# A change to a kernel

A Trainium2 kernel in Tile. Each change is traced through the code before it is run; then its result is given, and at the end why.

## The inputs

From the reference program:

~~~python
D_MODEL = 2048
BATCH = 1
SEQ = 1024
DEPTH = 1
D_MIX = D_MODEL
CONV_K = 4
S5_WIDTH = D_MIX // 4
S5_GROUP = 16
S5_NGROUPS = S5_WIDTH // S5_GROUP
S5_STATE = 64
S5_DT_MIN = 1e-3
S5_DT_MAX = 1e-1
ML_HEADS = 4
ML_DV = 192
ML_DQK = ML_DV // 2
ML_WIDTH = ML_HEADS * ML_DV
ML_QK_DIM = ML_HEADS * ML_DQK
ML_CHUNK = 64
SSD_WIDTH = D_MIX - S5_WIDTH - ML_WIDTH
SSD_HEADDIM = 64
SSD_HEADS = SSD_WIDTH // SSD_HEADDIM
SSD_GROUPS = 4
SSD_RATIO = SSD_HEADS // SSD_GROUPS
SSD_STATE = 128
SSD_CHUNK = 128
SSD_CONV_DIM = SSD_WIDTH + 2 * SSD_GROUPS * SSD_STATE
SSD_DT_MIN = 1e-3
SSD_DT_MAX = 1e-1
IN_SIZES = (S5_WIDTH, S5_WIDTH,
            2 * ML_QK_DIM, ML_WIDTH,
            ML_HEADS, ML_HEADS, ML_WIDTH,
            ML_WIDTH,
            SSD_CONV_DIM, SSD_HEADS, SSD_WIDTH)
N_IN = sum(IN_SIZES)
DEEPNORM_ALPHA = (2.0 * DEPTH) ** 0.25
DEEPNORM_BETA = (8.0 * DEPTH) ** -0.25
EPS = 1e-5
kernel_name = 'hybrid_s5_mlstm_ssd_parallel_heads'
~~~

The reference program's inputs, by name, type and shape:

~~~text
x: float32 [1, 1024, 2048]
w_in: float32 [1, 2048, 6676]
w_out: float32 [1, 2048, 2048]
ln_g: float32 [1, 2048]
ln_b: float32 [1, 2048]
s5_lambda_re: float32 [1, 32, 64]
s5_lambda_im: float32 [1, 32, 64]
s5_log_step: float32 [1, 32]
s5_b_re: float32 [1, 32, 64, 16]
s5_b_im: float32 [1, 32, 64, 16]
s5_c_re: float32 [1, 32, 16, 64]
s5_c_im: float32 [1, 32, 16, 64]
s5_d: float32 [1, 512]
s5_w_glu: float32 [1, 512, 512]
s5_b_glu: float32 [1, 512]
ml_conv_w: float32 [1, 4, 768]
ml_conv_b: float32 [1, 768]
ml_i_bias: float32 [1, 4]
ml_f_bias: float32 [1, 4]
ml_norm_g: float32 [1, 768]
ssd_conv_w: float32 [1, 4, 1792]
ssd_conv_b: float32 [1, 1792]
ssd_dt_bias: float32 [1, 12]
ssd_a_log: float32 [1, 12]
ssd_d: float32 [1, 12]
ssd_norm_g: float32 [1, 768]
~~~

## The kernel

This version passes the check below. Parts that the changes do not touch are left out, as marked.

~~~python
from contextlib import ExitStack
import concourse.bass as bass
import concourse.tile as tile
from concourse import mybir
from concourse.masks import make_identity
from concourse._compat import with_exitstack
F32 = mybir.dt.float32
F32R = mybir.dt.float32r
BF16 = mybir.dt.bfloat16
I32 = mybir.dt.int32
AF = mybir.ActivationFunctionType
ALU = mybir.AluOpType
PSUM = bass.MemoryType.PSUM
DRAM = bass.MemoryType.DRAM
P = 128
L = 1024
D = 2048
HT = 512
NK = 16
EPS = 1e-5
ALPHA = 2.0 ** 0.25
QSC = 96.0 ** -0.5
NEG = -1.0e30
_W = dict(ssd_conv_w=56, ssd_conv_b=14, ml_conv_w=24, ml_conv_b=6, ssd_d=6, ssd_norm_g=6, ml_norm_g=6, s5_b_glu=4, s5_lre=32, s5_lim=32, s5_lst=32)
_COLS, NCOL = {}, 0
# ... lines 26 to 29 left out
def hybrid_trunk(ctx: ExitStack, tc: tile.TileContext, a: dict, out: bass.AP, dbg=None):
    nc = tc.nc
    pe, act, dve, pool, sync = nc.tensor, nc.scalar, nc.vector, nc.gpsimd, nc.sync
    cp = ctx.enter_context(tc.tile_pool(name="cp", bufs=1))
    xp = ctx.enter_context(tc.tile_pool(name="xp", bufs=8))
    wp = ctx.enter_context(tc.tile_pool(name="wp", bufs=3))
    gp = ctx.enter_context(tc.tile_pool(name="gp", bufs=34))
    sp = ctx.enter_context(tc.tile_pool(name="sp", bufs=2))
    pj = ctx.enter_context(tc.tile_pool(name="pj", bufs=4, space=PSUM))
    mx = ctx.enter_context(tc.tile_pool(name="mx", bufs=4, space=PSUM))
    dr = ctx.enter_context(tc.tile_pool(name="dr", bufs=1, space=DRAM))
    if dbg is not None:
        mixT = dbg
    else:
        mixT = dr.tile([D, L], F32, name="mixT", tag="mixT")
    def gt(name, shape=(P, HT), dtype=F32):
        return gp.tile(list(shape), dtype, name=name, tag="g")
    def pm(name):
        return mx.tile([P, HT], F32, name=name, tag="mx")
    ident = cp.tile([P, P], F32, name="ident")
    make_identity(nc, ident)
    identb = cp.tile([P, P], BF16, name="identb")
    pool.tensor_copy(out=identb, in_=ident)
    tri = cp.tile([P, P], F32, name="tri")
    pool.memset(tri, 1.0)
    pool.affine_select(out=tri, in_=tri, pattern=[[1, P]], compare_op=ALU.is_ge, fill=0.0, base=0, channel_multiplier=-1)
    maskb = cp.tile([P, P], BF16, name="maskb")
    pool.memset(maskb, 0.0)
    pool.affine_select(out=maskb, in_=maskb, pattern=[[1, P]], compare_op=ALU.is_ge, fill=NEG, base=0, channel_multiplier=-1)
    ones = cp.tile([P, P], F32, name="ones")
    pool.memset(ones, 1.0 / 768.0)
    sgn = cp.tile([P, 1], F32, name="sgn")
    pool.memset(sgn[0:64], 1.0)
    pool.memset(sgn[64:128], -1.0)
    def onehot(name, ncol, offs):
        t = cp.tile([P, ncol], F32, name=name + "_f")
        pool.memset(t, 0.0)
        for off in offs:
            pool.affine_select(out=t, in_=t, pattern=[[-1, ncol]], compare_op=ALU.not_equal, fill=1.0, base=-off, channel_multiplier=1)
        tr = cp.tile([P, ncol], F32R, name=name)
        act.copy(out=tr, in_=t)
        return tr
    cols = cp.tile([P, NCOL], F32, name="cols")
    act.dma_start(out=cols, in_=a["cols"])
    def col(nm, shape=None):
        o, w = _COLS[nm]
        v = cols[:, o:o + w]
        return v if shape is None else v.rearrange("p (x y) -> p x y", x=shape)
    gbias = cp.tile([P, 20], F32, name="gbias")
    act.dma_start(out=gbias, in_=a["gate_bias"].partition_broadcast(P))
    nega = cp.tile([P, 12], F32, name="nega")
    act.dma_start(out=nega, in_=a["ssd_a_log"].partition_broadcast(P))
    act.activation(out=nega, in_=nega, func=AF.Exp)
    dve.tensor_scalar_mul(nega, nega, -1.0)
    cw_s, cb_s = col("ssd_conv_w", 14), col("ssd_conv_b")
    cw_q, cb_q = col("ml_conv_w", 6), col("ml_conv_b")
    d_col, sg_col, mg_col = col("ssd_d"), col("ssd_norm_g"), col("ml_norm_g")
    bglu = col("s5_b_glu")
    oh_s = onehot("oh_s", 12, (0, 32))
    oh_a = onehot("oh_a", 4, (0, 32))
    oh_a2 = onehot("oh_a2", 4, (64, 96))
    halo_s = cp.tile([P, 14, 3], F32, name="halo_s")
    halo_q = cp.tile([P, 6, 3], F32, name="halo_q")
    pool.memset(halo_s, 0.0)
    pool.memset(halo_q, 0.0)
    st_s = cp.tile([P, 768], F32, name="st_s")
    st_m = cp.tile([96, 4, 193], F32, name="st_m")
    mcar = cp.tile([4, 1], F32, name="mcar")
    pool.memset(mcar, 0.0)
    rows_s = cp.tile([48, HT], F32R, name="rows_s")
    pool.memset(rows_s.bitcast(F32), 0.0)
    rows_m = cp.tile([P, HT], F32R, name="rows_m")
    pool.memset(rows_m.bitcast(F32), 0.0)
    vx = cp.tile([P, 4, 4, 193], F32, name="vx")
    pool.memset(vx[:, :, :, 192:193], 1.0)
    rho = cp.tile([P, 32], F32, name="rho")
    s5d = {}
    for nm in ("R", "O", "T0", "T1"):
        s5d[nm] = dr.tile([8, P, HT], F32, name="s5" + nm, tag="s5" + nm)
    s5d["K"] = dr.tile([240, HT], F32, name="s5K", tag="s5K")
    s5d["u"] = dr.tile([L, HT], F32, name="s5u", tag="s5u")
    s5d["z"] = dr.tile([HT, L], F32, name="s5z", tag="s5z")
    class Background:
        def __init__(self):
            self.q, self.acc = [], 0.0
        def add(self, gen, rate=1.0):
            self.q.append((gen, rate))
        def tick(self):
            if not self.q:
                return
            self.acc += self.q[0][1]
            while self.acc >= 1.0 and self.q:
                self.acc -= 1.0
                if next(self.q[0][0], self) is self:
                    self.q.pop(0)
        def drain(self):
            for g, _ in self.q:
                for _ in g:
                    pass
            self.q, self.acc = [], 0.0
    bg = Background()
    def split(raw, th, tl):
        act.copy(out=th, in_=raw)
        dve.tensor_sub(out=tl, in0=raw, in1=th.bitcast(F32))
    class Tokens:
        def __init__(self, src, nm):
            self.src, self.nm, self.h, self.l = src, nm, [], []
        def load(self, kk):
            assert kk == len(self.h)
            r = wp.tile([P, 2, HT], F32, name=f"{self.nm}r{kk}", tag="wr")
            sync.dma_start(out=r, in_=self.src(kk))
            th = xp.tile([P, 2, HT], F32R, name=f"{self.nm}h{kk}", tag="xh")
            tl = xp.tile([P, 2, HT], F32R, name=f"{self.nm}l{kk}", tag="xl")
            split(r, th, tl)
            self.h.append(th)
            self.l.append(tl)
    class Weights:
        def __init__(self):
            self.plan, self.ready, self.at = [], [], 0
        def emit(self):
            src, shape = self.plan[self.at]
            n = f"w{self.at}"
            self.at += 1
            r = wp.tile(list(shape), F32, name=n + "r", tag="wr")
            sync.dma_start(out=r, in_=src)
            th = wp.tile(list(shape), F32R, name=n + "h", tag="wh")
            tl = wp.tile(list(shape), F32R, name=n + "l", tag="wl")
            split(r, th, tl)
            self.ready.append((th, tl))
        def next(self, ahead=True):
            if not self.ready:
                self.emit()
            t = self.ready.pop(0)
            if ahead and not self.ready and self.at < len(self.plan):
                self.emit()
            return t
    W = Weights()
    def plan_c(t):
        W.plan += [(a["w_c"][t, u], (P, 8, P)) for u in range(2)]
    def plan_t(src, N):
        W.plan += [(src[u], (P, 2, N)) for u in range(8)]
    def proj_c(X, nm):
        ps = pj.tile([P, HT], F32, name=nm + "p", tag="pj")
        for u in range(2):
            wh, wl = W.next()
            for k in range(8):
                K = u * 8 + k
                x_h, x_l = X.h[K // 2][:, K % 2, :], X.l[K // 2][:, K % 2, :]
                pe.matmul(ps, lhsT=wh[:, k, :], rhs=x_h, start=(K == 0), stop=False)
                pe.matmul(ps, lhsT=wh[:, k, :], rhs=x_l, start=False, stop=False)
                pe.matmul(ps, lhsT=wl[:, k, :], rhs=x_h, start=False, stop=(K == 15))
            if u == 0:
                bg.tick()
        return ps
    def proj_t(X, N, nm, evac, toks=(0, 1, 2, 3), before=None, after=None):
        ps = {t: pj.tile([P, HT], F32, name=f"{nm}p{t}", tag="pj") for t in toks}
        for u in range(8):
            if before is not None:
                before(u)
            wh, wl = W.next()
            if u in (0, 7):
                order = [(t, k) for t in toks for k in range(2)]
            else:
                order = [(t, k) for k in range(2) for t in toks]
            for t, k in order:
                K = 2 * u + k
                s_h, s_l = X.h[u][:, k, t * P:(t + 1) * P], X.l[u][:, k, t * P:(t + 1) * P]
                o = ps[t][:, :N]
                pe.matmul(o, lhsT=s_h, rhs=wh[:, k, :], start=(K == 0), stop=False)
                pe.matmul(o, lhsT=s_h, rhs=wl[:, k, :], start=False, stop=False)
                pe.matmul(o, lhsT=s_l, rhs=wh[:, k, :], start=False, stop=(K == 15))
                if K == 15:
                    evac(t, ps[t])
            if after is not None:
                after(u)
            bg.tick()
    def conv(ps, halo, cw, cb, t, dest, nm):
        stg = sp.tile([P, 3 + HT], F32, name=nm + "st", tag="cst")
        act.copy(out=stg[:, 3:], in_=ps)
        pool.tensor_copy(out=stg[:, 0:3], in_=halo[:, t, :])
        pool.tensor_copy(out=halo[:, t, :], in_=stg[:, HT:HT + 3])
        c = gt(nm + "cv")
        dve.tensor_scalar(out=c, in0=stg[:, 0:HT], scalar1=cw[:, t, 0:1], scalar2=cb[:, t:t + 1], op0=ALU.mult, op1=ALU.add)
        for j in range(1, 4):
            dve.scalar_tensor_tensor(out=c, in0=stg[:, j:j + HT], scalar=cw[:, t, j:j + 1], in1=c, op0=ALU.mult, op1=ALU.add)
        act.activation(out=dest, in_=c, func=AF.Silu)
    def gates(h, G):
        n = f"gt{h}"
        V = G[:, :, 0:16]
        def s16(k):
            return sp.tile([P, 4, 16], F32, name=f"{n}{k}", tag=f"gs{k}", bufs=1)
        t, e, r, s, w, q = (s16(k) for k in "abcdef")
        dve.scalar_tensor_tensor(out=t, in0=V, scalar=-1.0, in1=V, op0=ALU.mult, op1=ALU.min)
        act.activation(out=e, in_=t, func=AF.Exp)
        dve.tensor_scalar_add(r, e, 2.0)
        dve.reciprocal(r, r)
        dve.tensor_mul(out=s, in0=e, in1=r)
        dve.tensor_mul(out=w, in0=s, in1=s)
        dve.tensor_scalar_mul(q, w, 1.0 / 15.0)
        for c in (13.0, 11.0, 9.0, 7.0, 5.0, 3.0):
            dve.scalar_tensor_tensor(out=q, in0=q, scalar=1.0 / c, in1=w, op0=ALU.add, op1=ALU.mult)
        dve.scalar_tensor_tensor(out=q, in0=q, scalar=1.0, in1=s, op0=ALU.add, op1=ALU.mult)
        dve.tensor_scalar_mul(q, q, 2.0)
        DT = sp.tile([P, 4, 12], F32, name=n + "DT", tag="DT")
        LC = sp.tile([P, 4, 16], F32, name=n + "LC", tag="LC")
        dve.scalar_tensor_tensor(out=DT, in0=G[:, :, 0:12], scalar=0.0, in1=q[:, :, 0:12], op0=ALU.max, op1=ALU.add)
        dve.scalar_tensor_tensor(out=LC[:, :, 12:16], in0=G[:, :, 12:16], scalar=0.0, in1=q[:, :, 12:16], op0=ALU.min, op1=ALU.subtract)
        dve.tensor_tensor(out=LC[:, :, 0:12], in0=DT, in1=nega.unsqueeze(1).to_broadcast([P, 4, 12]), op=ALU.mult)
        ps = pm(n + "cs")
        pe.matmul(ps[:, :64], lhsT=tri, rhs=LC.rearrange("p c k -> p (c k)"), start=True, stop=True)
        NC = sp.tile([P, 4, 16], F32, name=n + "NC", tag="NC")
        dve.tensor_scalar_mul(NC.rearrange("p c k -> p (c k)"), ps[:, :64], -1.0)
        return DT, LC, NC
    def ssd_rows(h, LC):
        ps = pm(f"sr{h}")
        for c in range(4):
            pe.matmul(ps[0:12, c * P:(c + 1) * P], lhsT=LC[:, c, 0:12], rhs=tri, start=True, stop=True)
        act.copy(out=rows_s[0:12, :], in_=ps[0:12, :])
        dve.tensor_sub(out=rows_s[32:44, :], in0=ps[0:12, :], in1=rows_s[0:12, :].bitcast(F32))
    def ssd_super(h, sgp, tiles, DT, NC, ys):
        n = f"s{h}{sgp}"
        xs, BT, CT = tiles[0:3], tiles[3:5], tiles[5:7]
# ... lines 252 to 256 left out
        def xt(cs):
            for c in cs:
                pt = pm(n + f"xt{c}")
                for t in range(3):
                    pe.transpose(pt[:, t * P:(t + 1) * P], xs[t][:, c * P:(c + 1) * P], ident)
                dtx[c] = gt(n + f"dx{c}", (P, 6, 64))
                dve.tensor_tensor(out=dtx[c], in0=pt[:, :384].rearrange("p (a b) -> p a b", b=64),
                                  in1=DT[:, c, 6 * sgp:6 * sgp + 6].unsqueeze(2).to_broadcast([P, 6, 64]), op=ALU.mult)
# ... lines 265 to 277 left out
        def sel(k):
            hd = 6 * sgp + k
            pb = pm(n + f"pb{k}")
            pe.matmul(pb, lhsT=oh_s[0:48, hd:hd + 1].to_broadcast([48, P]), rhs=rows_s, start=True, stop=True)
            Es[k] = gt(n + f"E{k}")
            act.activation(out=Es[k], in_=pb, func=AF.Exp)
            pbs[k] = pb
        def mask(k):
            hd, gg = 6 * sgp + k, k // 3
            pb = pbs.pop(k)
            pe.matmul(pb, lhsT=identb, rhs=maskb.unsqueeze(1).to_broadcast([P, 4, P]), start=False, stop=True, skip_group_check=True)
            Lm = gt(n + f"L{k}")
            for c in range(4):
                sl = slice(c * P, (c + 1) * P)
                act.activation(out=Lm[:, sl], in_=pb[:, sl], func=AF.Exp, bias=NC[:, c, hd:hd + 1])
            if k % 3 == 0:
                wdx[gg] = [gt(n + f"wd{gg}{i}", (P, 2, 3, 64)) for i in range(2)]
            for c in range(4):
                if h == 1 and c == 3:
                    continue
                pool.tensor_scalar_mul(wdx[gg][c // 2][:, c % 2, k % 3, :], dtx[c][:, k, :], Lm[:, c * P + 127:c * P + 128])
            Ms[k] = gt(n + f"M{k}")
            dve.tensor_tensor(out=Ms[k], in0=Lm, in1=cbs[gg], op=ALU.mult)
            Cs[k] = gt(n + f"C{k}")
            pool.tensor_tensor(out=Cs[k], in0=Es[k], in1=CT[gg], op=ALU.mult)
        def states(gg):
            g = 2 * sgp + gg
            car = st_s[:, g * 192:(g + 1) * 192]
            S = [None if h == 0 else car]
# ... lines 307 to 320 left out
        def ydiag(k):
            t, q0 = k // 2, 64 * (k % 2)
            if t not in yps:
                yps[t] = pm(n + f"y{t}")
            y = yps[t]
            for c in range(4):
                sl = slice(c * P, (c + 1) * P)
                pe.matmul(y[q0:q0 + 64, sl], lhsT=dtx[c][:, k, :], rhs=Ms[k][:, sl], start=(c == 0), stop=False, skip_group_check=True)
        def yoff(k):
            t, q0, gg = k // 2, 64 * (k % 2), k // 3
            y = yps[t]
            for c in range(4):
                if Ss[gg][c] is None:
                    continue
                sl = slice(c * P, (c + 1) * P)
                pe.matmul(y[q0:q0 + 64, sl], lhsT=Ss[gg][c][:, 64 * (k % 3):64 * (k % 3) + 64], rhs=Cs[k][:, sl], start=False, stop=True, skip_group_check=True)
        def evac(t, q0, q1):
            s = slice(q0, q1)
            dve.scalar_tensor_tensor(out=yt[t][s], in0=xs[t][s], scalar=d_col[s, 3 * sgp + t:3 * sgp + t + 1], in1=yps[t][s], op0=ALU.mult, op1=ALU.add)
# ... lines 340 to 391 left out
    def ssd_finish(h, yg):
# ... lines 393 to 401 left out
        ps = pm(f"ms{h}")
        pe.matmul(ps, lhsT=ones, rhs=sm, start=True, stop=True)
# ... lines 404 to 408 left out
        for t in range(6):
            dve.scalar_tensor_tensor(out=yg[t], in0=yg[t], scalar=sg_col[:, t:t + 1], in1=rs, op0=ALU.mult, op1=ALU.mult)
            sync.dma_start(out=mixT[1280 + t * P:1280 + (t + 1) * P, h * HT:(h + 1) * HT], in_=yg[t])
            if t % 2:
                yield
    def ml_gates(h, G, LC, NC, res):
        n = f"mg{h}"
        def rows(src, rhs, nm):
            ps = pm(n + nm)
            for c in range(4):
                pe.matmul(ps[0:4, c * P:(c + 1) * P], lhsT=src(c), rhs=rhs, start=True, stop=True)
            return ps
        lf = gt(n + "lf", (4, HT))
        act.copy(out=lf, in_=rows(lambda c: LC[:, c, 12:16], ident, "plf")[0:4, :])
        ir = gt(n + "ir", (4, HT))
        act.copy(out=ir, in_=rows(lambda c: G[:, c, 16:20], ident, "pir")[0:4, :])
        pb = rows(lambda c: LC[:, c, 12:16], tri, "pb")
        b = gt(n + "b", (4, HT))
        act.copy(out=b, in_=pb[0:4, :])
        m = gt(n + "m", (4, HT))
        dve.tensor_tensor_scan(out=m, data0=lf, data1=ir, initial=mcar, op0=ALU.add, op1=ALU.max)
        mst = sp.tile([4, 4], F32, name=n + "mst", tag="mst")
        pool.tensor_copy(out=mst[:, 0:1], in_=mcar)
        pool.tensor_copy(out=mst[:, 1:4], in_=m[:, P - 1:3 * P:P])
        pool.tensor_copy(out=mcar, in_=m[:, HT - 1:HT])
        A = gt(n + "A", (4, HT))
        dve.tensor_tensor(out=A, in0=b, in1=m, op=ALU.subtract)
        act.copy(out=rows_m[0:4, :], in_=A)
        A2 = gt(n + "A2", (4, HT))
        ms = mst.unsqueeze(2).to_broadcast([4, 4, P])
        dve.tensor_tensor(out=A2.rearrange("p (c k) -> p c k", k=P), in0=A.rearrange("p (c k) -> p c k", k=P), in1=ms, op=ALU.add)
        act.copy(out=rows_m[64:68, :], in_=A2)
        th = gt(n + "th", (4, HT))
        act.copy(out=th, in_=rows_m[0:4, :].bitcast(F32))
        dve.tensor_sub(out=rows_m[32:36, :], in0=A, in1=th)
        th2 = gt(n + "th2", (4, HT))
        act.copy(out=th2, in_=rows_m[64:68, :].bitcast(F32))
        dve.tensor_sub(out=rows_m[96:100, :], in0=A2, in1=th2)
        Bj = sp.tile([P, 4, 4], F32, name=n + "Bj", tag="mBj")
        dve.tensor_tensor(out=Bj, in0=G[:, :, 16:20], in1=NC[:, :, 12:16], op=ALU.add)
        yield
        yield
        mt = pm(n + "mt")
        for c in range(4):
            pe.transpose(mt[:, 4 * c:4 * c + 4], m[:, c * P:(c + 1) * P], ident[0:4, 0:4])
        em = sp.tile([P, 16], F32, name=n + "em", tag="mem")
        act.activation(out=em, in_=mt[:, 0:16], func=AF.Exp, scale=-1.0)
        res += [Bj, em]
    def relay(dst, src, t):
        r = t * P
        while r < (t + 1) * P:
            hd = r // 96
            e = min((hd + 1) * 96, (t + 1) * P)
            sync.dma_start(out=dst[hd][r - hd * 96:e - hd * 96, :], in_=src[r - t * P:e - t * P, :])
            r = e
    def ml_mix(h, qT, kT, Bj, em, res):
        n = f"m{h}"
        hm = [[None, None] for _ in range(4)]
        msq = sp.tile([P, 16], F32, name=n + "msq", tag="msq")
        dec = sp.tile([96, 4, 4], F32, name=n + "dec", tag="mdec")
        Dm, qs, Pm, wk = [None] * 4, [None] * 4, [None] * 4, [None] * 4
        def scores(hd):
            pb = pm(n + f"pb{hd}")
            pe.matmul(pb, lhsT=oh_a2[:, hd:hd + 1].to_broadcast([P, P]), rhs=rows_m, start=True, stop=True)
            E = gt(n + f"E{hd}", (96, HT))
            act.activation(out=E, in_=pb[0:96, :], func=AF.Exp)
            pd = pm(n + f"pd{hd}")
            pe.matmul(pd, lhsT=oh_a[:, hd:hd + 1].to_broadcast([P, P]), rhs=rows_m, start=True, stop=False)
            pe.matmul(pd, lhsT=identb, rhs=maskb.unsqueeze(1).to_broadcast([P, 4, P]), start=False, stop=True)
            Dm[hd] = gt(n + f"D{hd}")
            for c in range(4):
                sl = slice(c * P, (c + 1) * P)
                act.activation(out=Dm[hd][:, sl], in_=pd[:, sl], func=AF.Exp, bias=Bj[:, c, hd:hd + 1])
            qs[hd] = gt(n + f"qs{hd}", (96, HT))
            dve.scalar_tensor_tensor(out=qs[hd], in0=qT[hd], scalar=QSC, in1=E, op0=ALU.mult, op1=ALU.mult)
            pool.tensor_copy(out=dec[:, hd, :], in_=E[:, P - 1:HT:P])
        def weigh(hd):
# ... lines 486 to 521 left out
        for hd in range(1, 4):
# ... lines 523 to 532 left out
        den = sp.tile([P, 16], F32, name=n + "den", tag="mden")
# ... lines 534 to 536 left out
        nd = sp.tile([P, 16], F32, name=n + "nd", tag="mnd")
# ... lines 538 to 540 left out
        t1 = sp.tile([P, 16], F32, name=n + "t1", tag="mt1")
# ... lines 542 to 548 left out
    def ml_finish(h, hm):
        for t in range(6):
            pt = pm(f"mf{h}{t}")
            for c in range(4):
                pe.transpose(pt[:, c * P:(c + 1) * P], hm[c][t // 3].rearrange("p a b -> p (a b)")[:, (t % 3) * P:(t % 3 + 1) * P], ident)
            o = gt(f"mo{h}{t}")
            dve.tensor_scalar_mul(o, pt, mg_col[:, t:t + 1])
            sync.dma_start(out=mixT[HT + t * P:HT + (t + 1) * P, h * HT:(h + 1) * HT], in_=o)
            yield
    def s5_setup():
        cur = [None, HT, 0]
        def st(shape=(P, 32), dtype=F32):
            w = 1
            for x_ in shape[1:]:
# ... lines 563 to 572 left out
        mul, add, sub = ALU.mult, ALU.add, ALU.subtract
        MAGIC = 12582912.0
        def ts(o, i, s1, o1, s2=None, o2=None):
            if s2 is None:
                dve.tensor_scalar(out=o, in0=i, scalar1=s1, scalar2=None, op0=o1)
            else:
                dve.tensor_scalar(out=o, in0=i, scalar1=s1, scalar2=s2, op0=o1, op1=o2)
        def stt(o, i, s1, o1, j, o2):
            dve.scalar_tensor_tensor(out=o, in0=i, scalar=s1, in1=j, op0=o1, op1=o2)
        def tt(o, i, j, op, eng=dve):
            eng.tensor_tensor(out=o, in0=i, in1=j, op=op)
        def rnd(o, i, scale=1.0):
            ts(o, i, scale, mul, MAGIC, add)
            ts(o, o, MAGIC, sub)
# ... lines 587 to 602 left out
        def cmul(ore, oim, are, aim, bre, bim, t):
            tt(t[0], are, bre, mul)
            tt(t[1], aim, bim, mul)
            tt(t[2], are, bim, mul)
            tt(t[3], aim, bre, mul)
            tt(ore, t[0], t[1], sub)
            tt(oim, t[2], t[3], add)
        lre, lim, lst = col("s5_lre"), col("s5_lim"), col("s5_lst")
        b1, b2, c1, c2 = (gt("s5" + nm, (P, 32, 16)) for nm in ("b1", "b2", "c1", "c2"))
        for t_, nm in ((b1, "s5_b1"), (b2, "s5_b2"), (c1, "s5_c1"), (c2, "s5_c2")):
# ... lines 613 to 615 left out
        pool.affine_select(out=dd, in_=dd, pattern=[[0, 32], [-1, 16]], compare_op=ALU.is_equal, fill=0.0, base=-112, channel_multiplier=1)
# ... lines 617 to 629 left out
        th = st()
# ... lines 631 to 672 left out
        def pw(o0, o1, a0, a1, b):
            w = o1 - o0
            bb = lambda t_: t_[:, b:b + 1, :].to_broadcast([P, w, 32])
            cmul(pdr[:, o0:o1, :], pdi[:, o0:o1, :], pdr[:, a0:a1, :], pdi[:, a0:a1, :], bb(pdr), bb(pdi), [t_[:, 0:w, :] for t_ in tmp])
# ... lines 677 to 709 left out
        def norm(cr, ci, t):
            tt(t[0], cr, cr, mul)
            tt(t[1], ci, ci, mul)
            tt(t[0], t[0], t[1], add)
            ts(t[0], t[0], -0.5, mul, 1.5, add)
            tt(cr, cr, t[0], mul)
            tt(ci, ci, t[0], mul)
# ... lines 717 to 719 left out
        for _ in range(3):
# ... lines 721 to 733 left out
        def grow(cr, ci, k, w, by_r, by_i):
            dve.tensor_copy(out=mr, in_=by_r)
            dve.tensor_copy(out=mi, in_=by_i)
            norm(mr, mi, (q1, q2))
            m3 = lambda t_: t_.unsqueeze(1).to_broadcast([P, w, 32])
            cmul(cr[:, k:k + w, :], ci[:, k:k + w, :], cr[:, k - w:k, :], ci[:, k - w:k, :], m3(mr), m3(mi), [t_[:, 0:w, :] for t_ in tw])
# ... lines 740 to 795 left out
    def s5_batch(sb, gT, ctx_):
        n = f"s5m{sb}"
        bt, hf = sb // 2, sb % 2
        def ld(nm):
            t_ = gt(n + nm)
            sync.dma_start(out=t_, in_=s5d[nm][sb])
            return t_
        if hf == 0:
            ctx_["ub"] = sp.tile([P, 8, P], F32, name=n + "u", tag="s5u", bufs=1)
# ... lines 805 to 809 left out
        R = ld("R")
        yield
        ps = pm(n + "U")
        for g in range(4):
            pe.transpose(ps[:, g * P:(g + 1) * P], up[:, g * P:(g + 1) * P], ident)
        U = gt(n + "U")
        act.copy(out=U, in_=ps)
# ... lines 817 to 821 left out
        A = pm(n + "b")
# ... lines 823 to 825 left out
        act.copy(out=As[0:64], in_=A[64:128])
        act.copy(out=As[64:128], in_=A[0:64])
# ... lines 828 to 835 left out
        act.copy(out=ws[0:64], in_=w[64:128])
        act.copy(out=ws[64:128], in_=w[0:64])
        x1, x2, X = gt(n + "x1"), gt(n + "x2"), gt(n + "X", (P, 4, P))
# ... lines 839 to 843 left out
        O = ld("O")
        M = gt(n + "M", (P, 8, 64))
        K = s5d["K"]
# ... lines 847 to 850 left out
        ps = pm(n + "y")
# ... lines 852 to 857 left out
        Y = ctx_["Y"]
# ... lines 859 to 862 left out
        if hf == 1:
# ... lines 864 to 871 left out
            yield
    def s5_mix(gT):
        for b in range(4):
            gT.append([gt(f"gT{b}{h}") for h in range(2)])
        ctxs = [{} for _ in range(4)]
        gens = [s5_batch(sb, gT, ctxs[sb // 2]) for sb in range(8)]
        live, t = [], 0
        while gens or live:
            if gens and t % 2 == 0:
                live.append(gens.pop(0))
            live = [g for g in live if next(g, live) is not live]
            t += 1
            yield
    def glu(h, gT):
        gh, gl = [], []
        for k in range(4):
            th, tl = gt(f"ggh{h}{k}", dtype=F32R), gt(f"ggl{h}{k}", dtype=F32R)
            split(gT[k][h], th, tl)
            gh.append(th)
            gl.append(tl)
        for u in range(2):
            wh, wl = W.next()
            for nn in range(2):
                nb = 2 * u + nn
                ps = pj.tile([P, HT], F32, name=f"glu{h}{nb}", tag="pj")
                for k in range(4):
                    sl = slice(nn * P, nn * P + P)
                    pe.matmul(ps, lhsT=wh[:, k, sl], rhs=gh[k], start=(k == 0), stop=False)
                    pe.matmul(ps, lhsT=wh[:, k, sl], rhs=gl[k], start=False, stop=False)
                    pe.matmul(ps, lhsT=wl[:, k, sl], rhs=gh[k], start=False, stop=(k == 3))
                sg = gt(f"gsg{h}{nb}")
                act.activation(out=sg, in_=ps, func=AF.Sigmoid, bias=bglu[:, nb:nb + 1])
                sz = gt(f"gsz{h}{nb}")
                sync.dma_start(out=sz, in_=s5d["z"][nb * P:(nb + 1) * P, h * HT:(h + 1) * HT])
                dve.tensor_mul(out=sg, in0=sg, in1=gT[nb][h])
                pool.tensor_mul(out=sg, in0=sg, in1=sz)
                sync.dma_start(out=mixT[nb * P:(nb + 1) * P, h * HT:(h + 1) * HT], in_=sg)
            bg.tick()
    def sg_tiles(sgp):
        return [3 * sgp + i for i in range(3)] + [6 + 2 * sgp, 7 + 2 * sgp] + [10 + 2 * sgp, 11 + 2 * sgp]
# ... lines 912 to 928 left out
    for nb in (0, 1, 2, 3, 0, 1, 2, 3, 3):
        plan_t(a["w_out"][nb], HT)
    def half(h, X, Xn, pre, first):
        def ev_u(t, ps):
            u = gt(f"uo{h}{t}")
            act.copy(out=u, in_=ps)
            sync.dma_start(out=s5d["u"][h * HT + t * P:h * HT + (t + 1) * P, :], in_=u)
        proj_t(X, HT, f"su{h}", ev_u, before=first)
        gT = []
        if h == 1:
            bg.add(s5_mix(gT))
        for t in range(4):
            ps = proj_c(X, f"s5z{h}_{t}")
# ... lines 942 to 945 left out
        G = sp.tile([P, 4, 20], F32, name=f"G{h}", tag="G")
        def ev_a(t, ps):
            dve.tensor_tensor(out=G[:, t, :], in0=ps[:, 0:20], in1=gbias, op=ALU.add)
            act.copy(out=vx[:, t, 0:2, 0:192], in_=ps[:, 20:404].rearrange("p (a b) -> p a b", b=192))
        def ev_b(t, ps):
            act.copy(out=vx[:, t, 2:4, 0:192], in_=ps[:, 0:384].rearrange("p (a b) -> p a b", b=192))
        proj_t(X, 404, f"vga{h}", ev_a)
        DT, LC, NC = gates(h, G)
        proj_t(X, 384, f"vgb{h}", ev_b)
        ssd_rows(h, LC)
        yg, mlg = [], []
        def xbc(sgp):
            tiles = []
            for t in sg_tiles(sgp):
                ps = proj_c(X, f"xbc{h}_{t}")
                dst = gt(f"xc{h}_{t}")
                conv(ps, halo_s, cw_s, cb_s, t, dst, f"xb{h}{t}")
                tiles.append(dst)
                bg.tick()
            return tiles
        tiles = xbc(0)
        bg.drain()
        if h == 1:
            glu(0, gT)
            glu(1, gT)
        bg.add(ml_gates(h, G, LC, NC, mlg))
        bg.add(ssd_super(h, 0, tiles, DT, NC, yg), 1.5)
        tiles = xbc(1)
        bg.drain()
        bg.add(ssd_super(h, 1, tiles, DT, NC, yg), 1.5)
        qT = [gt(f"qT{h}{i}", (96, HT)) for i in range(4)]
# ... lines 977 to 997 left out
            def ev_o(t, ps):
                sg = gt(f"sgo{h}{p}{t}", (P, 384))
                act.activation(out=sg, in_=ps[:, 0:384], func=AF.Sigmoid)
                hg[t][p] = gt(f"hg{h}{p}{t}", (P, 2, 192))
                for q in range(2):
                    dve.scalar_tensor_tensor(out=hg[t][p][:, q, :], in0=hm[t][p][:, q, 0:192], scalar=s[:, 4 * t + 2 * p + q:4 * t + 2 * p + q + 1],
                                             in1=sg[:, q * 192:(q + 1) * 192], op0=ALU.mult, op1=ALU.mult)
            proj_t(X, 384, f"o{h}{p}", ev_o)
        for p in range(2):
            def ev_z(t, ps):
                sz = gt(f"mzs{h}{p}{t}", (P, 384))
                act.activation(out=sz, in_=ps[:, 0:384], func=AF.Silu)
                o = hg[t][p].rearrange("p a b -> p (a b)")
                dve.tensor_mul(out=o, in0=o, in1=sz)
            proj_t(X, 384, f"z{h}{p}", ev_z, after=Xn.load if p == 1 else None)
        bg.drain()
        bg.add(ml_finish(h, hg))
    lng, lnb = [], []
    def layer_norm(h, t, r, st):
        mv = sp.tile([P, 2], F32, name=f"mv{h}{t}", tag="mv")
        dve.bn_aggr(out=mv, in_=st[t])
        rs = sp.tile([P, 2], F32, name=f"lrs{h}{t}", tag="lrs")
        dve.tensor_scalar_add(rs[:, 0:1], mv[:, 1:2], EPS)
        act.activation(out=rs[:, 0:1], in_=rs[:, 0:1], func=AF.Sqrt)
        dve.reciprocal(rs[:, 0:1], rs[:, 0:1])
        dve.scalar_tensor_tensor(out=rs[:, 1:2], in0=mv[:, 0:1], scalar=-1.0, in1=rs[:, 0:1], op0=ALU.mult, op1=ALU.mult)
        for nb in range(4):
            o = r[t][nb]
            act.activation(out=o, in_=o, func=AF.Identity, scale=rs[:, 0:1], bias=rs[:, 1:2])
            dve.tensor_mul(out=o, in0=o, in1=lng[nb])
            pool.tensor_add(out=o, in0=o, in1=lnb[nb])
            sync.dma_start(out=out[h * HT + t * P:h * HT + (t + 1) * P, nb * HT:(nb + 1) * HT], in_=o)
            if nb % 2:
                yield
    def outproj(h, X, Xn):
        r = [[None] * 4 for t in range(4)]
        st = [sp.tile([P, 4, 6], F32, name=f"bst{h}{t}", tag=f"bst{t}") for t in range(4)]
        for nb in range(4):
            def ev(t, ps):
                xn = gt(f"xn{h}{nb}{t}")
                sync.dma_start(out=xn, in_=a["x"][h * HT + t * P:h * HT + (t + 1) * P, nb * HT:(nb + 1) * HT])
                r[t][nb] = gt(f"r{h}{t}{nb}")
                dve.scalar_tensor_tensor(out=r[t][nb], in0=xn, scalar=ALPHA, in1=ps, op0=ALU.mult, op1=ALU.add)
                dve.bn_stats(out=st[t][:, nb, :], in_=r[t][nb])
            if h == 1 and nb == 3:
                proj_t(X, HT, f"op{h}{nb}a", ev, toks=(0, 1))
                bg.add(layer_norm(h, 0, r, st))
                bg.add(layer_norm(h, 1, r, st))
                proj_t(X, HT, f"op{h}{nb}b", ev, toks=(2, 3))
                bg.drain()
                for t in (2, 3):
                    for _ in layer_norm(h, t, r, st):
                        pass
            else:
                proj_t(X, HT, f"op{h}{nb}", ev, after=Xn.load if h == 0 and nb == 3 else None)
            if h == 0 and nb == 0:
                bg.drain()
# ... lines 1055 to 1059 left out
        if h == 0:
            for t in range(4):
                bg.add(layer_norm(h, t, r, st))
    mixsrc = lambda h: lambda kk: mixT[kk * 256:(kk + 1) * 256, h * HT:(h + 1) * HT].rearrange("(two p) n -> p two n", p=P)
    X = [Tokens(lambda kk, h=h: a["xT"][h, kk], f"x{h}") for h in range(2)] + [Tokens(mixsrc(h), f"y{h}") for h in range(2)]
    bg.add(s5_setup())
    half(0, X[0], X[1], None, X[0].load)
    half(1, X[1], X[2], None, None)
    outproj(0, X[2], X[3])
    outproj(1, X[3], None)
_OFF = dict(s5u=0, s5z=512, qk=1024, v=1792, i=2560, f=2564, o=2568, mz=3336, xbc=4104, dt=5896, sz=5908)
# ... lines 1071 to 1079 left out
    cols = [o["xbc"] + P * t for t in range(14)] + [o["qk"] + P * t for t in range(6)] + [o["sz"] + P * t for t in range(6)] + [o["s5z"] + P * t for t in range(4)]
    r["w_c"] = np.ascontiguousarray(np.stack([w[:, c:c + P].reshape(2, 8, P, P).transpose(0, 2, 1, 3) for c in cols]))
    def tm(m):
        return np.ascontiguousarray(m.reshape(8, 2, P, m.shape[1]).transpose(0, 2, 1, 3))
# ... lines 1084 to 1097 left out
    def dup(v):
        return np.concatenate([v.T, v.T], 0)
    def stack(u, v):
        return np.ascontiguousarray(np.concatenate([u, v], 1).transpose(1, 0, 2))
# ... lines 1102 to 1119 left out
_ORDER = ["x", "xT", "w_c", "w_vga", "w_t384", "w_s5u", "w_out", "w_glu", "gate_bias", "ssd_a_log", "cols",
          "s5_b1", "s5_b2", "s5_c1", "s5_c2", "s5_d", "ln_g", "ln_b"]
def kernel(**inputs):
# ... lines 1123 to 1130 left out
    for name in _ORDER:
        v = _np.ascontiguousarray(laid[name])
        arrays[f"in_{name}_dram"] = v
        args[name] = nc.dram_tensor(f"in_{name}_dram", v.shape, _mybir.dt.from_np(v.dtype), kind="ExternalInput").ap()
    o = nc.dram_tensor("out_0_dram", (L, D), F32, kind="ExternalOutput").ap()
# ... lines 1136 to 1140 left out
~~~

## The check

Each version is built for the chip and then run in the instruction-level simulator with its race detector on. The run must end, and the outputs must be finite and agree with the reference within bounds. A version can fail by a data race, a semaphore race, a deadlock, NaN or inf, wrong values, a read of memory that it has not written, or a refusal by the build. The simulator fills memory that was never written with NaN and refuses most reads of bytes that still belong to an earlier tile. Tile gives a tile its slot at its first write; tiles of one tag take their slots in the order in which the code first writes them, while other ready work may be reordered; a deadlock over slots is found when the kernel is built. The race detector takes semaphore waits and drains, with what follows from them, as order. Queue order serves between TensorE's matmuls and transposes, except in the row-tile case below; on another engine it does not order a compute instruction's write after an earlier compute instruction's read, whatever the distance. It also counts as data races, when nothing orders them, two engines on one PSUM bank and 32-partition quadrant, reads included; two matmuls from different row tiles of one tiling mode into one bank and quadrant; and two Pool instructions in which different Q7 cores both read or both write the same 16 partitions, the cores being counted from each operand's start partition. A wait on an engine's compute instruction covers its earlier compute instructions. Most reads of SBUF or PSUM bytes last written under another tensor's name are refused, padding included.

## Change 1, to the kernel above

~~~diff
--- before.py
+++ after.py
@@ -48,14 +48,11 @@
         return mx.tile([P, HT], F32, name=name, tag="mx")
     ident = cp.tile([P, P], F32, name="ident")
     make_identity(nc, ident)
-    identb = cp.tile([P, P], BF16, name="identb")
-    pool.tensor_copy(out=identb, in_=ident)
     tri = cp.tile([P, P], F32, name="tri")
     pool.memset(tri, 1.0)
     pool.affine_select(out=tri, in_=tri, pattern=[[1, P]], compare_op=ALU.is_ge, fill=0.0, base=0, channel_multiplier=-1)
-    maskb = cp.tile([P, P], BF16, name="maskb")
-    pool.memset(maskb, 0.0)
-    pool.affine_select(out=maskb, in_=maskb, pattern=[[1, P]], compare_op=ALU.is_ge, fill=NEG, base=0, channel_multiplier=-1)
+    def causal(t):
+        pool.affine_select(out=t, in_=t, pattern=[[0, 4], [1, P]], compare_op=ALU.is_ge, fill=0.0, base=0, channel_multiplier=-1)
     ones = cp.tile([P, P], F32, name="ones")
     pool.memset(ones, 1.0 / 768.0)
     sgn = cp.tile([P, 1], F32, name="sgn")
@@ -66,28 +63,30 @@
         pool.memset(t, 0.0)
         for off in offs:
             pool.affine_select(out=t, in_=t, pattern=[[-1, ncol]], compare_op=ALU.not_equal, fill=1.0, base=-off, channel_multiplier=1)
-        tr = cp.tile([P, ncol], F32R, name=name)
-        act.copy(out=tr, in_=t)
-        return tr
+        return t
     cols = cp.tile([P, NCOL], F32, name="cols")
-    act.dma_start(out=cols, in_=a["cols"])
     def col(nm, shape=None):
         o, w = _COLS[nm]
         v = cols[:, o:o + w]
         return v if shape is None else v.rearrange("p (x y) -> p x y", x=shape)
     gbias = cp.tile([P, 20], F32, name="gbias")
-    act.dma_start(out=gbias, in_=a["gate_bias"].partition_broadcast(P))
     nega = cp.tile([P, 12], F32, name="nega")
-    act.dma_start(out=nega, in_=a["ssd_a_log"].partition_broadcast(P))
-    act.activation(out=nega, in_=nega, func=AF.Exp)
-    dve.tensor_scalar_mul(nega, nega, -1.0)
     cw_s, cb_s = col("ssd_conv_w", 14), col("ssd_conv_b")
     cw_q, cb_q = col("ml_conv_w", 6), col("ml_conv_b")
     d_col, sg_col, mg_col = col("ssd_d"), col("ssd_norm_g"), col("ml_norm_g")
     bglu = col("s5_b_glu")
-    oh_s = onehot("oh_s", 12, (0, 32))
-    oh_a = onehot("oh_a", 4, (0, 32))
-    oh_a2 = onehot("oh_a2", 4, (64, 96))
+    oh_f = [onehot("oh_s", 12, (0, 32)), onehot("oh_a", 4, (0, 32)), onehot("oh_a2", 4, (64, 96))]
+    oh_s, oh_a, oh_a2 = (cp.tile([P, w], F32R, name=f"ohr{i}") for i, w in enumerate((12, 4, 4)))
+    def late_constants():
+        sync.dma_start(out=cols, in_=a["cols"])
+        sync.dma_start(out=gbias, in_=a["gate_bias"].partition_broadcast(P))
+        sync.dma_start(out=nega, in_=a["ssd_a_log"].partition_broadcast(P))
+        yield
+        for t, f in zip((oh_s, oh_a, oh_a2), oh_f):
+            act.copy(out=t, in_=f)
+        act.activation(out=nega, in_=nega, func=AF.Exp)
+        dve.tensor_scalar_mul(nega, nega, -1.0)
+        yield
     halo_s = cp.tile([P, 14, 3], F32, name="halo_s")
     halo_q = cp.tile([P, 6, 3], F32, name="halo_q")
     pool.memset(halo_s, 0.0)
@@ -132,15 +131,27 @@
         act.copy(out=th, in_=raw)
         dve.tensor_sub(out=tl, in0=raw, in1=th.bitcast(F32))
     class Tokens:
-        def __init__(self, src, nm):
-            self.src, self.nm, self.h, self.l = src, nm, [], []
+        def __init__(self, src, nm, early=False):
+            self.src, self.nm, self.h, self.l, self.early = src, nm, [], [], early
         def load(self, kk):
             assert kk == len(self.h)
+            if self.early:
+                self.load_early(kk)
+                return
             r = wp.tile([P, 2, HT], F32, name=f"{self.nm}r{kk}", tag="wr")
             sync.dma_start(out=r, in_=self.src(kk))
             th = xp.tile([P, 2, HT], F32R, name=f"{self.nm}h{kk}", tag="xh")
             tl = xp.tile([P, 2, HT], F32R, name=f"{self.nm}l{kk}", tag="xl")
             split(r, th, tl)
+            self.h.append(th)
+            self.l.append(tl)
+        def load_early(self, kk):
+            th = xp.tile([P, 2, HT], F32R, name=f"{self.nm}h{kk}", tag="xh")
+            tl = xp.tile([P, 2, HT], F32R, name=f"{self.nm}l{kk}", tag="xl")
+            for i in range(2):
+                r = gt(f"{self.nm}r{kk}{i}")
+                sync.dma_start(out=r, in_=self.src(kk)[:, i])
+                split(r, th[:, i], tl[:, i])
             self.h.append(th)
             self.l.append(tl)
     class Weights:
@@ -151,10 +162,15 @@
             n = f"w{self.at}"
             self.at += 1
             r = wp.tile(list(shape), F32, name=n + "r", tag="wr")
-            sync.dma_start(out=r, in_=src)
             th = wp.tile(list(shape), F32R, name=n + "h", tag="wh")
             tl = wp.tile(list(shape), F32R, name=n + "l", tag="wl")
-            split(r, th, tl)
+            if self.at == 1:
+                for i in range(2):
+                    sync.dma_start(out=r[:, i], in_=src[:, i])
+                    split(r[:, i], th[:, i], tl[:, i])
+            else:
+                sync.dma_start(out=r, in_=src)
+                split(r, th, tl)
             self.ready.append((th, tl))
         def next(self, ahead=True):
             if not self.ready:
@@ -181,6 +197,26 @@
             if u == 0:
                 bg.tick()
         return ps
+    def proj_pair(X, N, nm, evac, toks, lead=2):
+        ps = {t: pj.tile([P, HT], F32, name=f"{nm}p{t}", tag="pj") for t in toks}
+        units = []
+        for i in range(8 + lead):
+            if i < 8:
+                units.append(W.next())
+            for t, u in ((toks[0], i), (toks[1], i - lead)):
+                if not 0 <= u < 8:
+                    continue
+                wh, wl = units[u]
+                for k in range(2):
+                    s_h, s_l = X.h[u][:, k, t * P:(t + 1) * P], X.l[u][:, k, t * P:(t + 1) * P]
+                    o = ps[t][:, :N]
+                    K = 2 * u + k
+                    pe.matmul(o, lhsT=s_h, rhs=wh[:, k, :], start=(K == 0), stop=False)
+                    pe.matmul(o, lhsT=s_h, rhs=wl[:, k, :], start=False, stop=False)
+                    pe.matmul(o, lhsT=s_l, rhs=wh[:, k, :], start=False, stop=(K == 15))
+                if u == 7:
+                    evac(t, ps[t])
+            bg.tick()
     def proj_t(X, N, nm, evac, toks=(0, 1, 2, 3), before=None, after=None):
         ps = {t: pj.tile([P, HT], F32, name=f"{nm}p{t}", tag="pj") for t in toks}
         for u in range(8):
@@ -231,21 +267,34 @@
         dve.scalar_tensor_tensor(out=q, in0=q, scalar=1.0, in1=s, op0=ALU.add, op1=ALU.mult)
         dve.tensor_scalar_mul(q, q, 2.0)
         DT = sp.tile([P, 4, 12], F32, name=n + "DT", tag="DT")
-        LC = sp.tile([P, 4, 16], F32, name=n + "LC", tag="LC")
+        LC = gt(n + "LC", (P, 4, 68))
+        pool.memset(LC, 0.0)
         dve.scalar_tensor_tensor(out=DT, in0=G[:, :, 0:12], scalar=0.0, in1=q[:, :, 0:12], op0=ALU.max, op1=ALU.add)
-        dve.scalar_tensor_tensor(out=LC[:, :, 12:16], in0=G[:, :, 12:16], scalar=0.0, in1=q[:, :, 12:16], op0=ALU.min, op1=ALU.subtract)
+        dve.scalar_tensor_tensor(out=LC[:, :, 32:36], in0=G[:, :, 12:16], scalar=0.0, in1=q[:, :, 12:16], op0=ALU.min, op1=ALU.subtract)
         dve.tensor_tensor(out=LC[:, :, 0:12], in0=DT, in1=nega.unsqueeze(1).to_broadcast([P, 4, 12]), op=ALU.mult)
+        dve.tensor_copy(out=LC[:, :, 64:68], in_=G[:, :, 16:20])
+        return DT, LC
+    def cumulate(h, LC):
+        n = f"cu{h}"
         ps = pm(n + "cs")
-        pe.matmul(ps[:, :64], lhsT=tri, rhs=LC.rearrange("p c k -> p (c k)"), start=True, stop=True)
-        NC = sp.tile([P, 4, 16], F32, name=n + "NC", tag="NC")
-        dve.tensor_scalar_mul(NC.rearrange("p c k -> p (c k)"), ps[:, :64], -1.0)
-        return DT, LC, NC
-    def ssd_rows(h, LC):
-        ps = pm(f"sr{h}")
+        pe.matmul(ps[:, :144], lhsT=tri, rhs=LC[:, :, 0:36], start=True, stop=True)
+        NC = sp.tile([P, 4, 36], F32, name=n + "NC", tag="NC")
+        dve.tensor_scalar_mul(NC.rearrange("p c k -> p (c k)"), ps[:, :144], -1.0)
+        pr = pm(n + "r")
         for c in range(4):
-            pe.matmul(ps[0:12, c * P:(c + 1) * P], lhsT=LC[:, c, 0:12], rhs=tri, start=True, stop=True)
-        act.copy(out=rows_s[0:12, :], in_=ps[0:12, :])
-        dve.tensor_sub(out=rows_s[32:44, :], in0=ps[0:12, :], in1=rows_s[0:12, :].bitcast(F32))
+            pe.matmul(pr[0:36, c * P:(c + 1) * P], lhsT=LC[:, c, 0:36], rhs=tri, start=True, stop=True)
+        act.copy(out=rows_s[0:12, :], in_=pr[0:12, :])
+        dve.tensor_sub(out=rows_s[32:44, :], in0=pr[0:12, :], in1=rows_s[0:12, :].bitcast(F32))
+        b = gt(n + "b", (4, HT))
+        act.copy(out=b, in_=pr[32:36, :])
+        pt = pm(n + "t")
+        for c in range(4):
+            pe.transpose(pt[0:68, c * P:(c + 1) * P], LC[:, c, :], ident)
+        lf = gt(n + "lf", (4, HT))
+        act.copy(out=lf, in_=pt[32:36, :])
+        ir = gt(n + "ir", (4, HT))
+        act.copy(out=ir, in_=pt[64:68, :])
+        return NC, b, lf, ir
     def ssd_super(h, sgp, tiles, DT, NC, ys):
         n = f"s{h}{sgp}"
         xs, BT, CT = tiles[0:3], tiles[3:5], tiles[5:7]
@@ -285,11 +334,11 @@
         def mask(k):
             hd, gg = 6 * sgp + k, k // 3
             pb = pbs.pop(k)
-            pe.matmul(pb, lhsT=identb, rhs=maskb.unsqueeze(1).to_broadcast([P, 4, P]), start=False, stop=True, skip_group_check=True)
             Lm = gt(n + f"L{k}")
             for c in range(4):
                 sl = slice(c * P, (c + 1) * P)
                 act.activation(out=Lm[:, sl], in_=pb[:, sl], func=AF.Exp, bias=NC[:, c, hd:hd + 1])
+            causal(Lm)
             if k % 3 == 0:
                 wdx[gg] = [gt(n + f"wd{gg}{i}", (P, 2, 3, 64)) for i in range(2)]
             for c in range(4):
@@ -411,20 +460,8 @@
             sync.dma_start(out=mixT[1280 + t * P:1280 + (t + 1) * P, h * HT:(h + 1) * HT], in_=yg[t])
             if t % 2:
                 yield
-    def ml_gates(h, G, LC, NC, res):
+    def ml_gates(h, G, NC, b, lf, ir, res):
         n = f"mg{h}"
-        def rows(src, rhs, nm):
-            ps = pm(n + nm)
-            for c in range(4):
-                pe.matmul(ps[0:4, c * P:(c + 1) * P], lhsT=src(c), rhs=rhs, start=True, stop=True)
-            return ps
-        lf = gt(n + "lf", (4, HT))
-        act.copy(out=lf, in_=rows(lambda c: LC[:, c, 12:16], ident, "plf")[0:4, :])
-        ir = gt(n + "ir", (4, HT))
-        act.copy(out=ir, in_=rows(lambda c: G[:, c, 16:20], ident, "pir")[0:4, :])
-        pb = rows(lambda c: LC[:, c, 12:16], tri, "pb")
-        b = gt(n + "b", (4, HT))
-        act.copy(out=b, in_=pb[0:4, :])
         m = gt(n + "m", (4, HT))
         dve.tensor_tensor_scan(out=m, data0=lf, data1=ir, initial=mcar, op0=ALU.add, op1=ALU.max)
         mst = sp.tile([4, 4], F32, name=n + "mst", tag="mst")
@@ -445,7 +482,7 @@
         act.copy(out=th2, in_=rows_m[64:68, :].bitcast(F32))
         dve.tensor_sub(out=rows_m[96:100, :], in0=A2, in1=th2)
         Bj = sp.tile([P, 4, 4], F32, name=n + "Bj", tag="mBj")
-        dve.tensor_tensor(out=Bj, in0=G[:, :, 16:20], in1=NC[:, :, 12:16], op=ALU.add)
+        dve.tensor_tensor(out=Bj, in0=G[:, :, 16:20], in1=NC[:, :, 32:36], op=ALU.add)
         yield
         yield
         mt = pm(n + "mt")
@@ -473,12 +510,12 @@
             E = gt(n + f"E{hd}", (96, HT))
             act.activation(out=E, in_=pb[0:96, :], func=AF.Exp)
             pd = pm(n + f"pd{hd}")
-            pe.matmul(pd, lhsT=oh_a[:, hd:hd + 1].to_broadcast([P, P]), rhs=rows_m, start=True, stop=False)
-            pe.matmul(pd, lhsT=identb, rhs=maskb.unsqueeze(1).to_broadcast([P, 4, P]), start=False, stop=True)
+            pe.matmul(pd, lhsT=oh_a[:, hd:hd + 1].to_broadcast([P, P]), rhs=rows_m, start=True, stop=True)
             Dm[hd] = gt(n + f"D{hd}")
             for c in range(4):
                 sl = slice(c * P, (c + 1) * P)
                 act.activation(out=Dm[hd][:, sl], in_=pd[:, sl], func=AF.Exp, bias=Bj[:, c, hd:hd + 1])
+            causal(Dm[hd])
             qs[hd] = gt(n + f"qs{hd}", (96, HT))
             dve.scalar_tensor_tensor(out=qs[hd], in0=qT[hd], scalar=QSC, in1=E, op0=ALU.mult, op1=ALU.mult)
             pool.tensor_copy(out=dec[:, hd, :], in_=E[:, P - 1:HT:P])
@@ -882,13 +919,17 @@
             live = [g for g in live if next(g, live) is not live]
             t += 1
             yield
-    def glu(h, gT):
-        gh, gl = [], []
+    def glu_split(h, gT, gs):
+        gs += [[], []]
         for k in range(4):
             th, tl = gt(f"ggh{h}{k}", dtype=F32R), gt(f"ggl{h}{k}", dtype=F32R)
             split(gT[k][h], th, tl)
-            gh.append(th)
-            gl.append(tl)
+            gs[0].append(th)
+            gs[1].append(tl)
+            if k % 2:
+                yield
+    def glu(h, gT, gs):
+        gh, gl = gs
         for u in range(2):
             wh, wl = W.next()
             for nn in range(2):
@@ -934,7 +975,7 @@
             act.copy(out=u, in_=ps)
             sync.dma_start(out=s5d["u"][h * HT + t * P:h * HT + (t + 1) * P, :], in_=u)
         proj_t(X, HT, f"su{h}", ev_u, before=first)
-        gT = []
+        gT, gs = [], [[], []]
         if h == 1:
             bg.add(s5_mix(gT))
         for t in range(4):
@@ -950,9 +991,13 @@
         def ev_b(t, ps):
             act.copy(out=vx[:, t, 2:4, 0:192], in_=ps[:, 0:384].rearrange("p (a b) -> p a b", b=192))
         proj_t(X, 404, f"vga{h}", ev_a)
-        DT, LC, NC = gates(h, G)
-        proj_t(X, 384, f"vgb{h}", ev_b)
-        ssd_rows(h, LC)
+        DT, LC = gates(h, G)
+        cu = []
+        def late(u):
+            if u == 3:
+                cu.extend(cumulate(h, LC))
+        proj_t(X, 384, f"vgb{h}", ev_b, after=late)
+        NC, b, lf, ir = cu
         yg, mlg = [], []
         def xbc(sgp):
             tiles = []
@@ -963,12 +1008,16 @@
                 tiles.append(dst)
                 bg.tick()
             return tiles
+        if h == 1:
+            bg.add(glu_split(0, gT, gs[0]))
         tiles = xbc(0)
         bg.drain()
         if h == 1:
-            glu(0, gT)
-            glu(1, gT)
-        bg.add(ml_gates(h, G, LC, NC, mlg))
+            bg.add(glu_split(1, gT, gs[1]))
+            glu(0, gT, gs[0])
+            bg.drain()
+            glu(1, gT, gs[1])
+        bg.add(ml_gates(h, G, NC, b, lf, ir, mlg))
         bg.add(ssd_super(h, 0, tiles, DT, NC, yg), 1.5)
         tiles = xbc(1)
         bg.drain()
@@ -1013,7 +1062,7 @@
         bg.drain()
         bg.add(ml_finish(h, hg))
     lng, lnb = [], []
-    def layer_norm(h, t, r, st):
+    def layer_norm(h, t, r, st, last=False):
         mv = sp.tile([P, 2], F32, name=f"mv{h}{t}", tag="mv")
         dve.bn_aggr(out=mv, in_=st[t])
         rs = sp.tile([P, 2], F32, name=f"lrs{h}{t}", tag="lrs")
@@ -1025,7 +1074,7 @@
             o = r[t][nb]
             act.activation(out=o, in_=o, func=AF.Identity, scale=rs[:, 0:1], bias=rs[:, 1:2])
             dve.tensor_mul(out=o, in0=o, in1=lng[nb])
-            pool.tensor_add(out=o, in0=o, in1=lnb[nb])
+            (dve if last and nb in (1, 3) else pool).tensor_add(out=o, in0=o, in1=lnb[nb])
             sync.dma_start(out=out[h * HT + t * P:h * HT + (t + 1) * P, nb * HT:(nb + 1) * HT], in_=o)
             if nb % 2:
                 yield
@@ -1043,10 +1092,10 @@
                 proj_t(X, HT, f"op{h}{nb}a", ev, toks=(0, 1))
                 bg.add(layer_norm(h, 0, r, st))
                 bg.add(layer_norm(h, 1, r, st))
-                proj_t(X, HT, f"op{h}{nb}b", ev, toks=(2, 3))
+                proj_pair(X, HT, f"op{h}{nb}b", ev, (2, 3))
                 bg.drain()
                 for t in (2, 3):
-                    for _ in layer_norm(h, t, r, st):
+                    for _ in layer_norm(h, t, r, st, True):
                         pass
             else:
                 proj_t(X, HT, f"op{h}{nb}", ev, after=Xn.load if h == 0 and nb == 3 else None)
@@ -1061,7 +1110,8 @@
             for t in range(4):
                 bg.add(layer_norm(h, t, r, st))
     mixsrc = lambda h: lambda kk: mixT[kk * 256:(kk + 1) * 256, h * HT:(h + 1) * HT].rearrange("(two p) n -> p two n", p=P)
-    X = [Tokens(lambda kk, h=h: a["xT"][h, kk], f"x{h}") for h in range(2)] + [Tokens(mixsrc(h), f"y{h}") for h in range(2)]
+    X = [Tokens(lambda kk, h=h: a["xT"][h, kk], f"x{h}", h == 0) for h in range(2)] + [Tokens(mixsrc(h), f"y{h}") for h in range(2)]
+    bg.add(late_constants())
     bg.add(s5_setup())
     half(0, X[0], X[1], None, X[0].load)
     half(1, X[1], X[2], None, None)
~~~

### Trace

1. Hunks in order.
- `identb`, `maskb` removed; `causal(t)` is a Pool `affine_select` in place, fill 0.0.
- `onehot` returns the F32 tile; `oh_s/oh_a/oh_a2` copies and the `cols`, `gbias`, `nega` loads move into generator `late_constants`, on `sync`.
- `Tokens.load_early`: raw halves in tag `g`, split into `th[:, i]`, `tl[:, i]`.
- `Weights.emit`: first unit loaded and split in two halves.
- `proj_pair`: two `pj` tiles, list `units` of `wh`/`wl` tiles, `lead=2`.
- `gates`: `LC` becomes a `g` tile (P,4,68); `cumulate` uses three `mx` tiles, `NC` (P,4,36), `b`, `lf`, `ir` in `g`.
- `mask`, `scores`: mask matmul removed, `causal(Lm)`, `causal(Dm[hd])` after Exp.
- `ml_gates`: `rows` removed; `Bj` reads `NC[:, :, 32:36]`.
- `glu_split` separated from `glu`; `half` reorders calls.
- `layer_norm(last)`: some adds on DVE; `bg.add(late_constants())` first.

2. Are the late constants written before a read? The queue is [`late_constants`, `s5_setup`], rate 1.0. In `proj_t` "su0", tick 1 (u=0) traces the three DMAs; tick 2 traces the `oh` copies and `nega`; tick 3 meets the generator's end and pops it; tick 4 starts `s5_setup`, whose `col("s5_lre")` reads follow the `cols` DMA in trace order. `gbias` is first read in `ev_a`, `nega` in `gates`, `oh_s` in `sel`. All come later. The copies into F32R are ACT writes, as `split` makes. Closed by the order of the two `bg.add` lines.

3. `load_early` and the first weight unit. `self.src(kk)[:, i]` is (P, HT), the shape of `gt`. `th[:, 0]` and `th[:, 1]` cover the tile; each raw tile is freed after its `split`, two `g` slots of 34 per trip. In `emit`, `self.at += 1` precedes the test, so `self.at == 1` is plan entry 0. That entry is consumed by `proj_t` "su0" with `wh[:, k, :]`, k in 0..1, N=512, so `range(2)` covers (P,2,512). The plan order sits in left-out lines 912 to 928.

4. Does `proj_pair` deadlock on `wh`/`wl` (bufs=3)? `W.next()` emits one unit ahead. At i=0 unit 0 is popped, unit 1 emitted; i=1 emits unit 2; i=2 emits unit 3 before the matmuls of (t2,u2) and (t3,u0). Unit 3 needs unit 0's slot, free after (t3,u0), which needs only unit 0 and `ps[3]`. The slot is given at the first write, so `act.copy(out=th...)` of unit 3 waits for those matmuls; they wait on nothing behind it. At i=5, unit 6 waits for (t3,u3), same trip. At i=7 the plan is exhausted; `evac(2)` at i=7, `evac(3)` at i=9 (u=7). No cycle. Unit count is 8, as for the replaced `proj_t`. Each token has its own bank, `start=(K == 0)`, `stop=(K == 15)`.

5. `cumulate`. `LC` is 272 fp32, 1088 B, inside a `g` slot; `pool.memset(LC, 0.0)` writes every column before the DVE writes to 0:12, 32:36, 64:68. `rhs=LC[:, :, 0:36]` gives 4×36=144 columns, matching `ps[:, :144]` and `NC` (P,4,36); `NC[:, c, hd]` for hd<12 is unchanged in meaning and 32:36 is the old 12:16. `pr[0:36]`: four `start=True` matmuls on disjoint columns, none accumulating; the Trainium skill, PSUM — Partial Sum Buffer, states that `first_mm` clears bits and leaves data. ACT and DVE both read `pr[0:12]`, ordered by the DVE read of `rows_s[0:12]` that ACT wrote. `pt[0:68]` is an fp32 transpose with a 128×128 `ident`; reads start at partitions 32 and 64, all written. `b`, `lf`, `ir` land at partition 0, so the scan's SBUF inputs share a start. `late(3)` fills `cu` once with four items.

6. Slots in `g`. `b`, `lf`, `ir` now live through `xbc(0)` and, at h=1, `glu`. At h=1 during `xbc(0)`: `gT` 8, `b/lf/ir` 3, `gs[0]` 8, `tiles` up to 7, `cv` 1: 27, plus whatever `s5_mix` still holds. `glu_split(0)` is queued behind `s5_mix`, so it is traced after `s5_mix` ends. In `glu(0)`: 8+3+7+8=26, tick after u=0 adds four `gs[1]` tiles (30), `sg`, `sz` 2 each pass (32), with `gT[0][0]`, `gT[1][0]` freed after u=0. The tick after u=1 adds four more while `gs[0]` is being released. Peak is about 32 of 34 for printed tiles. `gs += [[], []]` extends the passed list in place, and `gh, gl = gs` runs after the drain that fills it. Tiles held by left-out parts of `half` and `s5_batch` are not counted; a slot deadlock there stays open.

7. What did the removed mask matmul do? It added `NEG` to `pb` where column < partition, before `act.activation(out=Lm[:, sl], in_=pb[:, sl], func=AF.Exp, bias=NC[:, c, hd:hd + 1])`, so those entries were exp(-1e30)=0. Now Exp sees cum[i] − cum[j], with i the column in the chunk, j the partition. `LC[:, :, 0:12] = DT * nega` is negative, so for i<j the argument is the positive sum of dt·exp(a_log) over steps i+1..j, up to 127 steps (i=0, j=127). fp32 Exp overflows past about 88.7, an average of 0.7 per step.

8. Is 0.7 reached? `DT` is softplus of projection plus `gbias`. `SSD_DT_MAX = 1e-1` bounds the bias part; the projection of x spreads it, and at unit spread the mean of softplus near bias −2.3 is about 0.15. With 12 heads and exp(a_log) of order 10, a step is near 1 to 1.6 and the sum passes 100. Even at dt 0.06 and A 12 the sum is 91. The values of `ssd_a_log` are not printed, so the overflow is likely, and data-dependent. The Trainium skill, ScalarE: Activation LUTs, notes that exp overflows far positive. An inf is then written to `Lm` in SBUF.

9. Does the inf travel? `causal(Lm)` keeps i − j ≥ 0 in each of four 128-blocks (`[[0, 4], [1, P]]`, 512 elements) and fills the rest with 0.0: a select, so inf is replaced before `Ms`, and column `c * P + 127` is unmasked. Tile orders ACT write, Pool rewrite, DVE read on one tile. The final outputs would be clean; the inf stands on the way, in the activation's output, which `causal` then reads. In `scores`, the masked argument sums log-sigmoid forget gates, smaller, and comes after `ssd_super(0, 0)`.

10. `sel` left `pb` with `start=True, stop=True`; both readers are now ACT only, so the removed PE write takes no needed wait with it. `layer_norm(last)` adds `o` and `lnb[nb]` on DVE, both starting at partition 0. SBUF growth is `NC` by 160 B×... 576−256=320 B×2 bufs, against `LC` tag, `identb`, `maskb` removed (1024 B): a net fall. `ssd_super`, `weigh`, `states` are partly left out.

11. Weighing. Steps 2 to 5 and 10 close on printed lines. A build-time slot deadlock in `g` (step 6) would come first but the printed count stays under 34. The unmasked Exp in `mask` at h=0, sgp=0 or 1 is schedule-independent and depends only on the data (steps 7, 8); the inf it writes is cleared by `causal(Lm)` only afterwards. The forecast is a non-finite value met at or just after that activation, with a pass as the main alternative if only final outputs are examined.

Verdict before the run: it produces NaN or inf (chance of passing: 36 in 100).

### Result

The version produced NaN or inf.

~~~text
NonfiniteError: dt.float32@s00pb0_2666_set:[[512, 128], [1, 128]]_acted has 2472 nonfinite elements, 15.087890625%
~~~

## Trying a fix

Steps 7 and 8 found it: `s00pb0` is `pb` for h=0, sgp=0, k=0, and 2472 of one 128×128 block's 16384 Exp results are non-finite, 15.09%. The mask must precede Exp, in SBUF since Pool cannot reach PSUM. `scores` shares the slip.

~~~diff
--- before.py
+++ after.py
@@ -53,5 +53,5 @@
     pool.affine_select(out=tri, in_=tri, pattern=[[1, P]], compare_op=ALU.is_ge, fill=0.0, base=0, channel_multiplier=-1)
     def causal(t):
-        pool.affine_select(out=t, in_=t, pattern=[[0, 4], [1, P]], compare_op=ALU.is_ge, fill=0.0, base=0, channel_multiplier=-1)
+        pool.affine_select(out=t, in_=t, pattern=[[0, 4], [1, P]], compare_op=ALU.is_ge, fill=NEG, base=0, channel_multiplier=-1)
     ones = cp.tile([P, P], F32, name="ones")
     pool.memset(ones, 1.0 / 768.0)
@@ -338,6 +338,7 @@
             for c in range(4):
                 sl = slice(c * P, (c + 1) * P)
-                act.activation(out=Lm[:, sl], in_=pb[:, sl], func=AF.Exp, bias=NC[:, c, hd:hd + 1])
+                dve.tensor_scalar(out=Lm[:, sl], in0=pb[:, sl], scalar1=NC[:, c, hd:hd + 1], scalar2=None, op0=ALU.add)
             causal(Lm)
+            act.activation(out=Lm, in_=Lm, func=AF.Exp)
             if k % 3 == 0:
                 wdx[gg] = [gt(n + f"wd{gg}{i}", (P, 2, 3, 64)) for i in range(2)]
@@ -515,6 +516,7 @@
             for c in range(4):
                 sl = slice(c * P, (c + 1) * P)
-                act.activation(out=Dm[hd][:, sl], in_=pd[:, sl], func=AF.Exp, bias=Bj[:, c, hd:hd + 1])
+                dve.tensor_scalar(out=Dm[hd][:, sl], in0=pd[:, sl], scalar1=Bj[:, c, hd:hd + 1], scalar2=None, op0=ALU.add)
             causal(Dm[hd])
+            act.activation(out=Dm[hd], in_=Dm[hd], func=AF.Exp)
             qs[hd] = gt(n + f"qs{hd}", (96, HT))
             dve.scalar_tensor_tensor(out=qs[hd], in0=qT[hd], scalar=QSC, in1=E, op0=ALU.mult, op1=ALU.mult)
~~~

DVE adds the bias into SBUF, Pool replaces the masked entries by `NEG`, and Exp then gives zero there, as the old mask did; kept entries get the same sum. No tile or PSUM bank is added. DVE now reads `pb` beside ACT's read in `sel`, a pair that Tile orders by bank. The remaining risk is a second fault in the parts of the change that the stopped run never reached, such as `glu_split` or `proj_pair`. Chance of passing: 82 in 100.

The patched version passed the check.

The pass confirms that no non-finite value is left at `s00pb0` or later and that the check met no second fault; the version was not run on a chip. "The mask must precede Exp" is too strong: it is enough to hold the argument below overflow. The patch cures the fault and keeps the mask off TensorE, but gives up the fused bias and each block's own Exp. The `scores` hunk was not tested alone.

## Why change 1 failed

The deciding rule comes from the result: a non-finite activation output is refused at once, though a later select would clear it. In the original kernel these lines were protected by the `identb`/`maskb` matmul, which added `NEG` to PSUM before the Exp.

By the code, `causal(Lm)` in the failing version fills those entries with 0.0 before any other reader, so likely only the checker objects. The failing version was not run on a chip.

The trace in hindsight. Step 7 decided it, and step 9 placed the inf in the activation's output.

Step 8 guessed at unprinted `ssd_a_log` values. Its "1 to 1.6" per step agrees with the count: 2485 pairs lie 58 or more steps apart, close to the overflowed number, and 88.7 over 58 steps is about 1.5. Step 9's "smaller" for `scores` was a guess that omits the input-gate and `m` terms, and no run shows an overflow there; the patched version masks before the Exp there too.

Steps 3 and 6 rested on left-out lines, so step 11's "Steps 2 to 5 and 10 close on printed lines" is too strong for step 3, whose plan order is not printed, and for step 10, which itself ends on parts left out. Step 10's "160 B" is a slip beside its own 320 B; the net fall stands.

The result settles two doubts. Intermediate values are checked, and the `g` slot deadlock of step 6 did not occur, since the build succeeded. The patched version also keeps `proj_pair`, `cumulate` and `late_constants`.

To carry over. When a causal mask moves from an additive `NEG` before an Exp to a select after it, work out the sign and largest size of the Exp argument in the masked triangle. A cumulative decay difference is positive there and can pass 88.7 within a 128-step chunk.
